# A change to a kernel

A Trainium2 kernel in raw Bass. Each change is traced through the code before it is run; then its result is given, and at the end why.

## The inputs

From the reference program:

~~~python
D_MODEL = 1024
BATCH = 1
SEQ = 256
DEPTH = 2
N_BRANCH = 4
BRANCH_W = 256
GM_GROUPS = 4
GM_CHUNK = 128
GM_GD = BRANCH_W // GM_GROUPS
POOL_WINDOWS = (2, 4, 8, 16)
POOL_GD = BRANCH_W // len(POOL_WINDOWS)
ATT_HEADS = 4
ATT_HD = BRANCH_W // ATT_HEADS
IDX_HEADS = 4
IDX_HD = 32
TOPK_MAX = 256
Q_BLOCK = 128
REL_BUCKETS = 32
REL_MAX_DIST = 128
CONV_K = 31
D_FF = 2816
EPS = 1e-6
IN_SIZES = (2 * BRANCH_W, BRANCH_W, BRANCH_W, BRANCH_W, BRANCH_W, IDX_HEADS * IDX_HD, IDX_HD, IDX_HEADS, 2 * BRANCH_W, N_BRANCH * D_MODEL)
IN_COLS = 2 * BRANCH_W + 4 * BRANCH_W + IDX_HEADS * IDX_HD + IDX_HD + IDX_HEADS + 2 * BRANCH_W + N_BRANCH * D_MODEL
HEAD_DIM = 64
ROPE_DIM = HEAD_DIM // 4
ROPE_THETA = 500000.0
NEG_INF = -1e30
RMS_EPS = 1e-6
NSA_HEADS = 4
NSA_CMP_LEN = 32
NSA_CMP_STRIDE = 16
NSA_CMP_HIDDEN = 128
NSA_SEL_LEN = 64
NSA_SEL_TOPK = 16
NSA_WINDOW = 512
NSA_FORCE_SCORE = 1e4
DIL_PATTERNS = ((128, 1), (512, 4), (2048, 16))
DIL_HEADS_PER_GROUP = 2
def setup_inputs(seed=0):
    out = dict(first_inputs(seed))
    for name, value in second_inputs(seed + 1).items():
        if name != "x":
            out[name + "_2"] = value
    return out
def setup_inputs(seed=0):
    import zlib
    import numpy as np
    out = dict(_drawn_inputs(seed))
    spreads = {}
    factors = {'gm_v_g': 3.156,
     'conv_b': 2.726,
     'conv_ln_b': 4.887,
     'ada_b_2': 5.201,
     'norm_g_2': 6.042,
     'nsa_cmp_pe_2': 8.0,
     'nsa_cmp_w1_2': 2.702,
     'fox_f_bias_2': 3.029}
    for name, (base, spread) in spreads.items():
        noise = np.random.default_rng([zlib.crc32(name.encode()), seed]).standard_normal(out[name].shape)
        drawn = base * np.exp(spread * noise) if base else spread * noise
        out[name] = jnp.asarray(drawn.astype(out[name].dtype))
    for name, factor in factors.items():
        out[name] = (out[name] * factor).astype(out[name].dtype)
    return out
~~~

## The kernel

This version passes the check below. Parts that the changes do not touch are left out, as marked.

~~~python
from contextlib import ExitStack
from dataclasses import dataclass
import numpy as np
import concourse.bass as bass
from concourse import mybir
F32 = mybir.dt.float32
F32R = mybir.dt.float32r
ALU = mybir.AluOpType
ACT = mybir.ActivationFunctionType
AX = mybir.AxisListType
P = 128
D = 1024
C = D // P
T = 256
FF = 2816
NG = FF // T
DEPTH = 2
RING = 3
UNITS = 33
SLOT = 2096
# ... lines 21 to 31 stand in the diff
COLS2 += [[(652 + 256 * i, 256)] for i in range(3)]
COLS2 += [[(1420 + 256, 128), (2572 + 256, 134)], [(448, 64), (576, 76)]]
COLS2 += [[(1804 + 256 * i, 256)] for i in range(3)] + [None, None]
COLS2 += [[(2962 + 256 * i, 256)] for i in range(12)]
V1_PS, V1_CB, V1_LG, V1_LB, V1_DW, V1_N = 0, 2, 4, 6, 8, 70
# ... lines 37 to 39 left out
SIDE2 = {3: ["rope2"], 4: ["rope3"], 5: ["dup", "rope4"], 6: ["rope5"], 7: ["rope6"],
         8: ["qk d0"], 9: ["qk d1", "ke"], 10: ["qk d2"], 11: ["lf"], 12: ["fox"], 13: ["tr d0", "hid"],
         14: ["pv d0", "tr d1", "hidt"], 15: ["w2", "pv d1", "tr d2", "cqk"], 16: ["pv d2", "ctr", "qk s0"], 17: ["qk w0"],
         18: ["tr s0", "qk s1"], 19: ["cpv 0", "pv s0", "tr w0", "qk w1"], 20: ["pv w0", "tr s1", "qk f0"],
# ... lines 44 to 52 stand in the diff
    block: int
    l: int
    kind: str
    @property
# ... lines 57 to 66 left out
def ada_first(key):
    total = 0
    for k, bodies in ADA_BODIES.items():
# ... lines 70 to 99 left out
    def done(self, who, what):
        names = self.order.setdefault(who, {})
        assert (self.stage, what) not in names, (self.stage, what)
        names[self.stage, what] = len(names) + 1
        self.newest[who] = what, self.stage
        return 1
    def at(self, who, what, stage=None):
        return 1 if self.known is None else self.known[who][stage or self.stage, what]
def spread(ap, at, n):
    dims = [list(d) for d in ap.ap]
    dims.insert(at, [0, n])
    return bass.AP(ap.tensor, ap.offset, dims)
def window(ap, dims):
    return bass.AP(ap.tensor, ap.offset, [list(ap.ap[0])] + [list(d) for d in dims])
def program(nc, known, i, out):
    m = Counts(known)
    at, done = m.at, m.done
    with ExitStack() as ctx:
# ... lines 118 to 132 left out
        def place(where, *shape):
            size = int(np.prod(shape))
            a = used[where] + (used["shared"] if where != "shared" else 0)
            used[where] += size
            assert used["shared"] + max(used["block1"], used["block2"]) <= 21700
            v = arena[:, a:a + size]
            if len(shape) == 2:
                v = v.rearrange("p (a b) -> p a b", b=shape[1])
            if len(shape) == 3:
                v = v.rearrange("p (a b c) -> p a b c", b=shape[1], c=shape[2])
            return v
# ... lines 144 to 152 left out
        vec = place("shared", P)
# ... lines 154 to 162 left out
        G = place("block1", 32, T)
        P1 = place("block1", 4, CAUSAL)
        CA = P1[:, 0:2, 0:T]
        SG = P1[:, 2:4, 0:T]
        TB = place("block1", 4, CAUSAL)
        UT = place("block1", 2, T)
        PZ = place("block1", 2, 16 + T)
        SC = place("block1", 2, 16 + T)
        WK = place("block1", 2, 16 + T)
        PD = place("block1", 2, T)
        WI = place("block1", 2, 4)
# ... lines 174 to 180 stand in the diff
        WST = place("block1", 4, P)
        PW = place("block1", 2, 64)
        RC = place("block1", 2, T)
        GB = place("block1", 2, P)
        BG = place("block1", T)
        ms = place("block1", 8)
        BT = place("block1", 2, T)
# ... lines 188 to 203 left out
        NQ = place("block2", 2, T)
        KVC = place("block2", 16 + T)
        KSW = G2[:, 8, :]
        KSD = place("block2", 2, T)
        VSW = place("block2", 2, 140)
        DQK = place("block2", 6, T)
# ... lines 210 to 243 left out
        ps = ctx.enter_context(nc.psum_tensor("ps", [P, 8, 512], F32))
# ... lines 245 to 263 left out
        pe_done, act_done, dve_done, pool_done = sem("pe_done"), sem("act_done"), sem("dve_done"), sem("pool_done")
# ... lines 265 to 369 left out
        def _(pool):
# ... lines 371 to 374 left out
            def inverse_root(what, dst, src):
                pool.wait_ge(dve_done, at("dve", what.replace("r", "v", 1)))
                nc.gpsimd.tensor_tensor(dst, src, neg_half[:, 0:src.shape[1]], ALU.pow).then_inc(pool_done, done("pool", what))
# ... lines 378 to 404 left out
            def load_vrow(block, l):
                def rows(dst, src):
                    pool.dma_start(dst, src).then_inc(vrow_in, 16)
                if block == 1:
                    for name, row in (("pool_scale", V1_PS), ("conv_b", V1_CB), ("conv_ln_g", V1_LG), ("conv_ln_b", V1_LB)):
                        rows(vrow[row:row + 2], i[name][l].rearrange("(c p) -> c p", p=P))
                    rows(vrow[V1_DW:V1_N], i["conv_dw"][l].rearrange("j (c p) -> (j c) p", p=P))
# ... lines 412 to 423 left out
            def scale_group(p_tile, g, slot):
                pool.wait_ge(dve_done, at("dve", f"factor {g}"))
                for e in range(2):
                    for t, (o, w) in enumerate(SPAN):
# ... lines 428 to 445 stand in the diff
                if s.index:
                    pool.wait_ge(dve_done, at("dve", "hg 1 1", s.before))
                    load_post(s)
                pool.wait_ge(dve_done, at("dve", "n 1 1", s.before))
                if s.kind == "f1":
                    load_pre(s.index + 1)
                    if s.block == 1:
                        if s.l:
                            pool.wait_ge(act_done, at("act", "vec", "10f1"))
# ... lines 455 to 463 left out
                        nc.gpsimd.memset(CH[:, :, 0:30], 0.0).then_inc(pool_done, done("pool", "pads"))
                    else:
# ... lines 466 to 469 left out
                        for part in (KEH, KEL):
                            nc.gpsimd.tensor_copy(part, window(zero[:, 0:1], [[0, 32], [0, 32]]))
                        nc.gpsimd.memset(KVC[:, T:T + 16], 0.0).then_inc(pool_done, done("pool", "pads"))
                else:
# ... lines 474 to 478 left out
                    else:
                        if s.block == 1:
                            pool.wait_ge(act_done, at("act", "vec", "11f1"))
# ... lines 482 to 505 left out
            def mix(s):
                norm_tile(s.before, 1)
                m.stage = s.key
                for u in range(OUT1):
# ... lines 510 to 517 stand in the diff
                            for g in range(3):
                                scale_group(P2, g, g)
                        elif work[:2] == "qk" and work[3] != "d":
                            g = GROUPS2.index(work[3:])
                            scale_group(P2, g, g % 3)
                    if s.block == 1 and u in (BR1 + 1, BR1 + 2):
                        k = u - BR1
                        for b in range(4):
                            pair = slice(2 * b, 2 * b + 2)
                            pool.wait_ge(dve_done, at("dve", f"gated {k}" if b == 3 else f"gated {k} {b}"))
                            if k == 2:
                                pool.wait_ge(pool_done, at("pool", f"sum 1 {b}"))
                            nc.gpsimd.tensor_tensor(T8[:, pair, :], (G if k == 1 else T8)[:, pair, :], G[:, 8 * k + 2 * b:8 * k + 2 * b + 2, :],
                                                    ALU.add).then_inc(pool_done, done("pool", f"sum {k} {b}"))
                    if s.block == 2 and u == BR2 + 2:
                        for b in range(4):
                            pair = slice(2 * b, 2 * b + 2)
                            pool.wait_ge(dve_done, at("dve", "gated 1" if b == 3 else f"gated 1 {b}"))
                            nc.gpsimd.tensor_tensor(T8[:, pair, :], G2[:, pair, :], G2[:, 16 + 2 * b:18 + 2 * b, :],
                                                    ALU.add).then_inc(pool_done, done("pool", f"sum 1 {b}"))
                    if u == BR1 + (1 if s.block == 1 else 3):
                        pool.wait_ge(pool_done, at("pool", "sum 1 3"))
# ... lines 540 to 548 left out
            nc.gpsimd.memset(eps, EPS).then_inc(pool_done, done("pool", "eps"))
            nc.gpsimd.memset(neg_half, -0.5).then_inc(pool_done, done("pool", "neg_half"))
            nc.gpsimd.memset(mean_w, 1.0 / 256).then_inc(pool_done, done("pool", "mean_w"))
# ... lines 552 to 557 left out
            pool.wait_ge(pool_done, at("pool", "neg_half"))
# ... lines 559 to 582 left out
        def _(act):
            def split_hi(s, u):
                n = s.base + u
                act.wait_ge(raw_ready[n % RING], 32 * (n // RING + 1))
                if n >= RING:
                    act.wait_ge(unit_used, n - RING + 1)
                for dst, src in split_pieces(s, u, n % RING, hi):
                    last = nc.scalar.activation(dst, src, ACT.Copy)
                last.then_inc(hi_ready, 1)
# ... lines 592 to 618 left out
            def normed(s, t):
                m.stage = s.key if s else "setup"
                scale = 32.0 if STAGES[s.index + 1 if s else 0].block == 1 else 1.0
                for a in range(2):
                    act.wait_ge(pe_done, at("pe", f"tn {t} {a}"))
                    turned = ps[:, 4 + 2 * t + a, :].rearrange("p (c k) -> p c k", c=4)
                    nc.scalar.activation(NH[:, 4 * a:4 * a + 4, tile_of(t)], turned, ACT.Copy, scale=scale).then_inc(act_done, done("act", f"nh {t} {a}"))
# ... lines 626 to 631 left out
            def hidden(g, t):
                act.wait_ge(pe_done, at("pe", f"tr {g} {t}"))
                k = 2 * (g % 2)
                nc.scalar.activation(BH[:, k:k + 2, tile_of(t)], ps[:, 2 + t, 0:T].rearrange("p (a k) -> p a k", a=2), ACT.Copy)\
                    .then_inc(act_done, done("act", f"bh {g} {t}"))
            def ffn(s):
# ... lines 638 to 645 stand in the diff
                m.stage = s.key
                hidden(0, 0)
                if s.index == 0:
# ... lines 649 to 652 left out
                split_hi(s, 3)
                silu(s, 0, 1)
                split_hi(s, 4)
                hidden(0, 1)
                split_hi(s, 5)
# ... lines 658 to 660 left out
                split_hi(s, 6)
                hidden(1, 1)
                split_hi(s, 7)
                for g in range(2, NG - 1):
                    split_hi(s, unit_a(g + 1))
                    if g == VEC_BODY and vec_of(s):
                        n = vec_of(s)[2]
                        act.wait_ge(pe_done, at("pe", "vec"))
                        nc.scalar.activation(vec[:, 0:n], ps[:, 3, 0:n], ACT.Copy).then_inc(act_done, done("act", "vec"))
# ... lines 670 to 702 left out
            def turned_out(g):
                act.wait_ge(pe_done, at("pe", f"tr {g}"))
# ... lines 705 to 707 left out
            def heads_out(name, chunk):
                act.wait_ge(pe_done, at("pe", f"pv {name}"))
                nc.scalar.activation(BH[:, chunk, :], ps[:, 7, 0:T], ACT.Copy).then_inc(act_done, done("act", f"bh {chunk}"))
            def evac1(s, u):
# ... lines 712 to 716 left out
                elif u == POOL_U:
                    act.wait_ge(pool_done, at("pool", "pads", m.stage[:2] + "f1"))
# ... lines 719 to 731 left out
                ins.then_inc(act_done, done("act", f"ev {u}"))
            def side1(s, work):
                if work == "gm1":
                    act.wait_ge(dve_done, at("dve", "b0"))
                    nc.scalar.activation(BH[:, 0:2, :], BT, ACT.Copy).then_inc(act_done, done("act", "bh b0"))
                elif work == "pool1":
                    act.wait_ge(pe_done, at("pe", "pw"))
                    act.wait_ge(dve_done, at("dve", "bl b0"))
                    for c in range(2):
                        ins = nc.scalar.activation(BT[:, c, :], ps[:, 3, T * c:T * c + T], ACT.Copy, scale=vec[:, V1_PS + c:V1_PS + c + 1])
                    ins.then_inc(act_done, done("act", "b1"))
                    act.wait_ge(act_done, at("act", "b1"))
                    nc.scalar.activation(BH[:, 2:4, :], BT, ACT.Copy).then_inc(act_done, done("act", "bh b1"))
                elif work[:3] == "idx":
                    t = int(work[4:])
                    o, w = SPAN[t]
                    act.wait_ge(pe_done, at("pe", work))
                    for h in range(4):
                        if h >= 2 or t:
                            act.wait_ge(dve_done, at("dve", f"score {t} {h - 2}" if h >= 2 else f"score 0 {h + 2}"))
                        nc.scalar.activation(REL[:, h % 2, 0:w], ps[:, 3 + h, 0:w], ACT.Relu, scale=32 ** -0.5)\
                            .then_inc(act_done, done("act", f"rel {t} {h}"))
                elif work == "ln1":
                    act.wait_ge(dve_done, at("dve", "xc"))
                    act.wait_ge(dve_done, at("dve", "bl b1"))
                    nc.scalar.activation(BT, ACC, ACT.Square).then_inc(act_done, done("act", "xcsq"))
                elif work == "ln2":
                    root("ln", 7, T)
                elif work == "ln3":
                    act.wait_ge(dve_done, at("dve", "lnx"))
                    for c in range(2):
                        ins = nc.scalar.activation(BT[:, c, :], ACC[:, c, :], ACT.Silu, bias=vec[:, V1_LB + c:V1_LB + c + 1],
                                                   scale=vec[:, V1_LG + c:V1_LG + c + 1])
                    ins.then_inc(act_done, done("act", "b3"))
                    act.wait_ge(act_done, at("act", "b3"))
                    nc.scalar.activation(BH[:, 6:8, :], BT, ACT.Copy).then_inc(act_done, done("act", "bh b3"))
                elif work[:2] == "tr":
                    turned_out(int(work[3:]))
                elif work[:2] == "pv":
                    heads_out(work[3:], 4 + int(work[3:]))
            def evac2(s, u):
# ... lines 773 to 799 left out
                ins.then_inc(act_done, done("act", f"ev {u}"))
            def side2(s, work):
                what, _, g = work.partition(" ")
# ... lines 803 to 805 left out
                elif work == "ke":
                    act.wait_ge(dve_done, at("dve", "ke"))
                    act.wait_ge(pool_done, at("pool", "pads", m.stage[:2] + "f1"))
# ... lines 809 to 846 left out
                elif what == "tr":
                    turned_out(GROUPS2.index(g))
                elif what == "pv" and g in CHUNK2:
                    heads_out(GROUPS2.index(g), CHUNK2[g])
            def exps(block, works):
                for work in works:
                    if work[:2] != "qk":
# ... lines 854 to 857 left out
                    else:
                        k = GROUPS2.index(work[3:])
                        softmax_exp(P2, k, k % 3)
                        if work == "qk d2":
# ... lines 862 to 865 left out
                    act.wait_ge(dve_done, at("dve", f"y {b}"))
                    nc.scalar.activation(NH[:, 2 * b:2 * b + 2, :], T8[:, 2 * b:2 * b + 2, :], ACT.Copy).then_inc(act_done, done("act", f"yh {b}"))
            def mix(s):
                p = STAGES[s.index - 1]
# ... lines 870 to 877 stand in the diff
                        split_hi(s, u + 2)
                        exps(s.block, side_work(s, u - 1))
                    (evac1 if s.block == 1 else evac2)(s, u)
                    for work in side_work(s, u):
                        settle()
                        (side1 if s.block == 1 else side2)(s, work)
                gated_parts()
                split_hi(s, OUT1 + 2)
                split_hi(s, OUT1 + 3)
                out_squares(s, 0)
                new_squares(s, 0)
                split_hi(STAGES[s.index + 1], 0)
                normed(s, 0)
            m.stage = "setup"
            new_squares(None, 0)
            split_hi(STAGES[0], 0)
# ... lines 894 to 898 left out
            normed(None, 0)
# ... lines 900 to 905 left out
        def _(dve):
            def mine(what):
                dve.wait_ge(dve_done, at("dve", what))
# ... lines 909 to 912 left out
            def split_lo(s, u):
                n = s.base + u
                dve.wait_ge(hi_ready, n + 1)
                for (dst, src), (part, _) in zip(split_pieces(s, u, n % RING, lo), split_pieces(s, u, n % RING, hi)):
                    last = nc.vector.tensor_tensor(dst, src, part.bitcast(F32), ALU.subtract)
                last.then_inc(lo_ready, 1)
# ... lines 919 to 923 left out
            def new_x(s, t):
# ... lines 925 to 940 left out
                if s.block == 1:
                    nc.vector.scalar_tensor_tensor(out=stat[:, t, 2:3], in0=stat[:, t, 0:1], scalar=D * EPS, in1=stat[:, t, 1:2],
                                                   op0=ALU.add, op1=ALU.add).then_inc(dve_done, done("dve", f"v1 {t}"))
                    dve.wait_ge(pool_done, at("pool", f"r1 {t}"))
                    mine(f"hg {t} 1")
                    nc.vector.scalar_tensor_tensor(out=X[:, t, :], in0=HN[:, t, :], scalar=stat[:, t, 3:4], in1=X[:, t, :],
                                                   op0=ALU.mult, op1=ALU.add).then_inc(dve_done, done("dve", f"x {t}"))
                else:
                    mine(f"hg {t} 1")
                    nc.vector.tensor_tensor(X[:, t, :], HN[:, t, :], X[:, t, :], ALU.add).then_inc(dve_done, done("dve", f"x {t}"))
            def mean_square_new(s, t):
                m.stage = s.key if s else "setup"
                dve.wait_ge(act_done, at("act", f"xsq {t}"))
                nc.vector.tensor_scalar(stat[:, t, 5:6], stat[:, t, 4:5], D * EPS, None, ALU.add).then_inc(dve_done, done("dve", f"v2 {t}"))
            def norm(s, t):
# ... lines 956 to 958 left out
                dve.wait_ge(pool_done, at("pool", f"r2 {t}"))
# ... lines 960 to 969 left out
                if shifted:
                    dve.wait_ge(shift_in, 16 * (k - STAGES_1 + 1))
                    for a, part in enumerate(parts):
                        mine(f"scaled {t} {a}")
                        nc.vector.tensor_tensor(HN[:, t, part], HN[:, t, part], row_shift[:, part], ALU.add).then_inc(dve_done, done("dve", f"n {t} {a}"))
# ... lines 975 to 1009 left out
            def layer_gains(l):
                dve.wait_ge(act_done, at("act", "vec"))
                nc.vector.tensor_tensor(modl, mods[:, 72 * l:72 * l + 72], vec[:, V2_B:V2_PE], ALU.add).then_inc(dve_done, done("dve", "modl"))
# ... lines 1013 to 1083 left out
            def inverse_root(name, v, plus, r, root, step):
# ... lines 1085 to 1087 left out
                nc.vector.scalar_tensor_tensor(out=step, in0=v, scalar=plus, in1=r, op0=ALU.add, op1=ALU.mult).then_inc(dve_done, done("dve", name + " vr"))
# ... lines 1089 to 1097 left out
            def negated_logits(p_tile, g, slot, masks, by_head=None):
                dve.wait_ge(pe_done, at("pe", f"qk {g}"))
                if by_head is None:
                    take_wait()
                else:
                    for e in range(2):
                        last = nc.vector.tensor_tensor(p_tile[:, 2 * slot + e, :], ps[:, 3 + e, 0:CAUSAL], by_head(e), ALU.add)
# ... lines 1105 to 1107 left out
                for e in range(2):
                    for t, (o, w) in enumerate(SPAN):
# ... lines 1110 to 1112 left out
                        last = nc.vector.tensor_tensor_reduce(v, scores, masks(e)[:, o:o + w], -0.125, 3e38, ALU.add, ALU.min, NM[:, g, k:k + 1])
# ... lines 1114 to 1124 left out
                dve.wait_ge(act_done, at("act", f"bh {chunk}"))
                nc.vector.tensor_tensor(BL[:, chunk, :], ps[:, 7, 0:T], BH[:, chunk, :].bitcast(F32), ALU.subtract)\
                    .then_inc(dve_done, done("dve", f"bl {chunk}"))
            def branch_rest(k):
# ... lines 1129 to 1135 stand in the diff
                    take_wait()
                    for t in range(2):
                        last = nc.vector.tensor_tensor_reduce(PD[:, t, :], VG[:, t, :], VG[:, t, :], 1.0, 0.0, ALU.mult, ALU.add, ms[:, t:t + 1])
                    last.then_inc(dve_done, done("dve", "gm sum"))
                    mine("gm sum")
                    nc.vector.tensor_scalar(ms[:, 0:2], ms[:, 0:2], 1.0 / 256, EPS, ALU.mult, ALU.add).then_inc(dve_done, done("dve", "gm v"))
                    dve.wait_ge(pe_done, at("pe", "wsT"))
                    nc.vector.tensor_tensor(WST, ps[:, 3, :].rearrange("p (g t) -> p g t", g=4), spread(tri[:, 0:P], 1, 4), ALU.mult)\
                        .then_inc(dve_done, done("dve", "WST"))
                    dve.wait_ge(pool_done, at("pool", "gm r"))
# ... lines 1146 to 1149 left out
                elif work == "gm1":
                    dve.wait_ge(pe_done, at("pe", "mixed"))
                    for c in range(2):
                        last = nc.vector.tensor_tensor(BT[:, c, :].rearrange("p (a t) -> p a t", a=2), ps[:, 3, T * c:T * c + T].rearrange("p (a t) -> p a t", a=2),
                                                       spread(GB[:, c, :], 1, 2), ALU.add)
                    last.then_inc(dve_done, done("dve", "mixed"))
                    mine("mixed")
                    dve.wait_ge(act_done, at("act", f"ev {U_GATE}"))
                    nc.vector.tensor_tensor(BT, BT, UT, ALU.mult).then_inc(dve_done, done("dve", "b0"))
                    branch_rest(0)
                elif work == "pool0":
                    dve.wait_ge(act_done, at("act", f"ev {POOL_U}"))
                    A, B, n = SC, WK, 16 + T
                    for k, (dst, src, w, c) in enumerate(((A, PZ, 1, 0), (B, A, 2, 0), (A, B, 4, 1), (B, A, 8, 1))):
                        lo_x = 2 * w - 1
                        nc.vector.tensor_tensor(dst[:, c:2, lo_x:n], src[:, c:2, lo_x:n], src[:, c:2, lo_x - w:n - w], ALU.add)\
# ... lines 1166 to 1172 left out
                    nc.vector.tensor_tensor(PD, PD, PZ[:, :, 16:n], ALU.subtract).then_inc(dve_done, done("dve", "pd"))
                elif work == "pool1":
                    branch_rest(1)
                elif what == "idx":
                    t = int(g)
                    o, w = SPAN[t]
                    for h in range(4):
                        dve.wait_ge(act_done, at("act", f"rel {t} {h}"))
                        if h == 0:
                            if t == 0:
                                mine("pd")
                            ins = nc.vector.tensor_scalar(SCf[:, o:o + w], REL[:, 0, 0:w], WI[:, t, 0:1], None, ALU.mult)
                        else:
                            mine(f"score {t} {h - 1}")
                            ins = nc.vector.scalar_tensor_tensor(out=SCf[:, o:o + w], in0=REL[:, h % 2, 0:w], scalar=WI[:, t, h:h + 1],
                                                                 in1=SCf[:, o:o + w], op0=ALU.mult, op1=ALU.add)
                        ins.then_inc(dve_done, done("dve", f"score {t} {h}"))
                    mine(f"score {t} 3")
                    nc.vector.tensor_tensor(WKf[:, o:o + w], SCf[:, o:o + w], causal[:, o:o + w], ALU.add).then_inc(dve_done, done("dve", f"scores {t}"))
                elif work == "convh":
                    dve.wait_ge(act_done, at("act", f"ev {CONV_G}"))
                    dve.wait_ge(pool_done, at("pool", "pads", m.stage[:2] + "f1"))
                    nc.vector.tensor_tensor(CH[:, :, 30:30 + T], CA, SG, ALU.mult).then_inc(dve_done, done("dve", "convh"))
                elif what == "top":
# ... lines 1197 to 1207 left out
                    if j == 7:
                        mine("taken 7")
                        nc.vector.tensor_scalar(SM, WKf[:, 0:CAUSAL], -2e38, NEG, ALU.is_ge, ALU.mult).then_inc(dve_done, done("dve", "not taken"))
# ... lines 1211 to 1233 stand in the diff
                elif work == "ln2":
                    mean_square("ln", 7, T)
                    nc.vector.tensor_tensor(ACC, ACC, spread(rms[:, 1, :], 1, 2), ALU.mult).then_inc(dve_done, done("dve", "lnx"))
                elif work == "ln3":
                    branch_rest(3)
                elif what == "qk":
                    k = int(g)
                    negated_logits(P1, k, k, lambda e: SM, lambda e: TB[:, 2 * k + e, :])
                elif what == "pv":
                    heads_rest(4 + int(g))
            def side2(s, work):
                what, _, g = work.partition(" ")
                if work[:4] == "rope":
                    u = int(work[4:])
                    dve.wait_ge(pe_done, at("pe", f"swap {u}"))
                    nc.vector.tensor_tensor(RT[:, 0], Z[:, u % 2], spread(ROPE[:, 0, :], 1, 2), ALU.mult)
                    nc.vector.tensor_tensor(RT[:, 1], ps[:, 4, :].rearrange("p (a t) -> p a t", a=2), spread(ROPE[:, 1, :], 1, 2), ALU.mult)\
                        .then_inc(dve_done, done("dve", f"parts {u}"))
                    mine(f"parts {u}")
                    if u == KV_U:
                        nc.vector.tensor_tensor(KVC[0:64, 0:T], RT[0:64, 0, 0, :], RT[0:64, 1, 0, :], ALU.add)
                        nc.vector.tensor_copy(KVC[64:128, 0:T], Z[64:128, u % 2, 0, :])
                        ins = nc.vector.tensor_tensor(KSW, RT[:, 0, 1, :], RT[:, 1, 1, :], ALU.add)
                    else:
                        dst = NQ if u == NQ_U else DQK[:, 2 * (u - DQK_U):2 * (u - DQK_U) + 2, :]
                        ins = nc.vector.tensor_tensor(dst, RT[:, 0], RT[:, 1], ALU.add)
                    ins.then_inc(dve_done, done("dve", f"rope {u}"))
                    mine(f"rope {u}")
                elif work == "ke":
                    dve.wait_ge(pool_done, at("pool", "pads", m.stage[:2] + "f1"))
# ... lines 1264 to 1271 left out
                elif work == "lf":
                    dve.wait_ge(act_done, at("act", f"ev {DVF_U}"))
                    nc.vector.tensor_tensor(LF[:, :, 0:6], FL[:, :, 0:6], spread(FB[:, 0:6], 1, 2), ALU.add).then_inc(dve_done, done("dve", "fx"))
                    dve.wait_ge(act_done, at("act", "fexp"))
                    nc.vector.tensor_scalar(LE[:, :, 0:6], LE[:, :, 0:6], 1.0, None, ALU.add).then_inc(dve_done, done("dve", "fexp1"))
# ... lines 1277 to 1285 left out
                elif work == "cqk":
# ... lines 1287 to 1294 left out
                    nc.vector.tensor_tensor(PC, PC, spread(CN[:, 0, :], 2, 16), ALU.subtract).then_inc(dve_done, done("dve", "cnm"))
# ... lines 1296 to 1301 left out
                    nc.vector.tensor_reduce(CN[:, 1, :], PC, AX.X, ALU.add).then_inc(dve_done, done("dve", "csum"))
# ... lines 1303 to 1310 left out
                    nc.vector.tensor_tensor(PC, PC, spread(CN[:, 2, :], 2, 16), ALU.mult).then_inc(dve_done, done("dve", "pc"))
# ... lines 1312 to 1328 left out
            def factors(block, works):
                for work in works:
# ... lines 1331 to 1342 left out
                    elif g == "d2":
# ... lines 1344 to 1350 left out
                        nc.vector.tensor_tensor(de, spread(D4[:, 0, :], 1, 3), nm, ALU.subtract).then_inc(dve_done, done("dve", "dmax"))
# ... lines 1352 to 1354 left out
                        nc.vector.tensor_tensor(D4[:, 1, :], DE[:, 1, 0:4], DE[:, 1, 4:8], ALU.add).then_inc(dve_done, done("dve", "dsum0"))
                        mine("dsum0")
                        nc.vector.tensor_tensor(D4[:, 1, :], D4[:, 1, :], DE[:, 1, 8:12], ALU.add).then_inc(dve_done, done("dve", "dsum"))
# ... lines 1358 to 1363 left out
            def gated(gates, n, last, sum_before):
# ... lines 1365 to 1368 left out
                for b in range(4):
# ... lines 1370 to 1372 left out
                    if last:
                        mine(f"gated {n}" if b == 3 else f"gated {n} {b}")
                        dve.wait_ge(pool_done, at("pool", f"{sum_before} {b}"))
                        y = T8[:, 2 * b:2 * b + 2, :]
                        nc.vector.tensor_tensor(y, y, gates[:, 2 * b:2 * b + 2, :], ALU.add).then_inc(dve_done, done("dve", f"y {b}"))
                        if b:
                            rest(b - 1)
                        if b == 3:
                            rest(3)
            def mix(s):
# ... lines 1383 to 1392 stand in the diff
                        gated(G2[:, 16:24, :], 1, False, None)
                    if u:
# ... lines 1395 to 1403 stand in the diff
                    if s.block == 2 and u == BR2:
                        gated(G2[:, 0:8, :], 0, False, None)
                    if s.block == 2 and u == BR2 + 2:
                        gated(G2[:, 8:16, :], 2, True, "sum 1")
                split_lo(s, OUT1 + 2)
                split_lo(s, OUT1 + 3)
# ... lines 1410 to 1412 left out
                split_lo(STAGES[s.index + 1], 0)
# ... lines 1414 to 1418 left out
            split_lo(STAGES[0], 0)
# ... lines 1420 to 1423 left out
        def _(pe):
# ... lines 1425 to 1460 left out
            def turn_hidden(g, t):
# ... lines 1462 to 1466 left out
                last.then_inc(pe_done, done("pe", f"tr {g} {t}"))
# ... lines 1468 to 1556 left out
            def extras(s, g):
# ... lines 1558 to 1564 left out
                if g == VEC_BODY and vec_of(s):
# ... lines 1566 to 1568 left out
                    nc.tensor.transpose(ps[:, 3, 0:n], vrow[0:n, :], ident[0:n, 0:n]).then_inc(pe_done, done("pe", "vec"))
# ... lines 1570 to 1573 left out
            def extras_kept(s, g, t):
                if t == 0 and ada_at(s.key, g - 1) is not None:
                    pe.wait_ge(dve_done, at("dve", f"mods {ada_at(s.key, g - 1)}"))
                if t == 1 and g == VEC_BODY and vec_of(s):
                    pe.wait_ge(act_done, at("act", "vec"))
                if t == 1 and g == ROWS_BODY and rows_of(s) is not None:
                    pe.wait_ge(act_done, at("act", "gain rows"))
            def scores(g, q, k, free):
# ... lines 1582 to 1587 left out
                last.then_inc(pe_done, done("pe", f"qk {g}"))
            def turned(p_tile, g, slot, free):
                pe.wait_ge(pool_done, at("pool", f"p {g}"))
# ... lines 1591 to 1595 left out
                last.then_inc(pe_done, done("pe", f"tr {g}"))
            def values(g, v, first, last_one, free):
# ... lines 1598 to 1604 left out
                last.then_inc(pe_done, done("pe", f"pv {g}"))
            def unit1(stage, u):
# ... lines 1607 to 1609 left out
                if 3 <= u < BR1:
                    pe.wait_ge(act_done, at("act", f"ev {u - 3}"))
# ... lines 1612 to 1619 left out
                else:
                    if u == BR1:
                        pe.wait_ge(dve_done, at("dve", "bl 5"))
                    if u == BR1 + 1:
                        pe.wait_ge(act_done, at("act", f"ev {BR1 - 1}"))
                    branch_unit(s, u - BR1, [(0, 2 * (u - BR1)), (1024, 2 * (u - BR1) + 1)], True, True).then_inc(unit_used, 1)
# ... lines 1626 to 1643 left out
            def side1(s, work):
                what, _, g = work.partition(" ")
                if work == "gm0":
# ... lines 1647 to 1649 left out
                elif work == "gm1":
# ... lines 1651 to 1657 left out
                elif work == "pool1":
                    pe.wait_ge(dve_done, at("dve", "pd"))
                    take_wait()
                    for k in range(4):
                        rows = slice(64 * (k % 2), 64 * (k % 2) + 64)
                        last = nc.tensor.matmul(ps[rows, 3, T * (k // 2):T * (k // 2) + T], PW[rows, k // 2, :], PD[rows, k // 2, :],
                                                start=True, stop=True)
                    last.then_inc(pe_done, done("pe", "pw"))
# ... lines 1666 to 1679 stand in the diff
                elif work == "ln2":
                    pe.wait_ge(act_done, at("act", "xcsq"))
                    for c in range(2):
                        last = nc.tensor.matmul(ps[:, 7, T:2 * T], mean_w, BT[:, c, :], start=c == 0, stop=c == 1)
                    last.then_inc(pe_done, done("pe", "ln stat"))
                elif what == "qk":
                    k = int(g)
                    scores(k, QT[:, k, :], KT[:, k, :], (dve_done, at("dve", f"nm {k - 1}")) if k else (act_done, at("act", "rel 1 3")))
                elif what == "tr":
                    k = int(g)
                    turned(P1, k, k, (act_done, at("act", f"pt {k - 1}")) if k else None)
                elif what == "pv":
# ... lines 1692 to 1694 left out
            def unit2(stage, u):
# ... lines 1696 to 1698 left out
                if 3 <= u < BR2:
                    before = u - 2 if u == W1_U else u - 3
                    pe.wait_ge(act_done, at("act", "hid" if before in (W1_U, W1_U + 1) else f"ev {before}"))
# ... lines 1702 to 1720 left out
                elif u == BR2 + 1:
                    pe.wait_ge(act_done, at("act", f"ev {BR2 - 1}"))
# ... lines 1723 to 1727 left out
            def side2(s, work):
                what, _, g = work.partition(" ")
                if work[:4] == "rope":
                    u = int(work[4:])
                    pe.wait_ge(act_done, at("act", f"ev {u}"))
# ... lines 1733 to 1787 left out
                elif what == "qk":
                    k, j = GROUPS2.index(g), int(g[1])
                    qk = {"d": lambda: (DQK[:, j, :], DQK[:, 3 + j, :]), "s": lambda: (NQ[:, j, :], KSD[:, 0, :]),
# ... lines 1791 to 1863 left out
            pe.wait_ge(pool_done, at("pool", "mean_w"))
# ... lines 1865 to 1900 left out
    both = np.concatenate([half, half], 1)
# ... lines 1902 to 1912 left out
    ins = {n: nc.dram_tensor(f"in_{n}", s, mybir.dt.float32, kind="ExternalInput").ap() for n, s in shapes.items()}
# ... lines 1914 to 1926 left out
~~~

## The check

Each version is built for the chip and then run in the instruction-level simulator with its race detector on. The run must end, and the outputs must be finite and agree with the reference within bounds. A version can fail by a data race, a semaphore race, a deadlock, NaN or inf, wrong values, a read of memory that it has not written, or a refusal by the build. The simulator fills memory that was never written with NaN and refuses most reads of bytes that still belong to an earlier tile.

## Change 1, to the kernel above

~~~diff
--- before.py
+++ after.py
@@ -21,11 +21,10 @@
 EPS = 1e-6
 NEG = -1e30
 TAKEN = -3e38
-POOL_TAPS = 13
 CAUSAL = P + T
 SPAN = ((0, P), (P, T))
-V_GATE, V_U, U_GATE, POOL_U, Q_U, K_U, IDX_U, CONV_A, CONV_G, GATES1, BR1, OUT1 = 0, 1, 2, 3, 4, 5, 6, 7, 8, 9, 25, 29
-COLS1 = [(256, 256), (1280, 256), (0, 256), (512, 256), (768, 256), (1024, 256), (1536, 164), (1700, 256), (1956, 256)]
+V_GATE, V_U, CONV_A, CONV_G, U_GATE, POOL_U, IDX_U, Q_U, K_U, GATES1, BR1, OUT1 = 0, 1, 2, 3, 4, 5, 6, 7, 8, 9, 25, 29
+COLS1 = [(256, 256), (1280, 256), (1700, 256), (1956, 256), (0, 256), (512, 256), (1536, 164), (768, 256), (1024, 256)]
 COLS1 += [(2212 + 256 * i, 256) for i in range(16)]
 DV_U, FV_U, NQ_U, KV_U, DQK_U, DVF_U, VG_U, FQK_U, W1_U, GATES2, BR2, OUT2 = 0, 1, 2, 3, 4, 7, 8, 9, 12, 14, 26, 29
 COLS2 = [[(1420, 256)], [(2572, 256)], [(0, 256)], [(256, 192), (512, 64)]]
@@ -44,9 +43,11 @@
          21: ["cpv 1", "pv s1", "tr w1", "qk f1"], 22: ["pv w1", "tr f0", "qk f2"], 23: ["pv f0", "tr f1"],
          24: ["pv f1", "tr f2"], 25: ["pv f2"]}
 CHUNK2 = {"w0": 0, "w1": 1, "d2": 2, "f0": 3, "f1": 4, "f2": 5}
-SIDE1 = {2: ["gm0"], 3: ["gm1"], 4: ["pool0"], 5: ["pool1"], 7: ["idx 0"], 8: ["idx 1"], 9: ["convh"],
-         **{10 + j: [f"top {j}", f"tap {j}"] for j in range(8)},
-         18: ["qk 0"], 19: ["ln1"], 20: ["tr 0", "qk 1"], 21: ["ln2"], 22: ["pv 0", "tr 1"], 23: ["pv 1", "ln3"]}
+SIDE1 = {2: ["gm0"], 4: ["convh", "taps"], 5: ["gm1", "taps"], 6: ["pool0"], 7: ["pool1", "taps"], 8: ["idx 0", "taps"], 9: ["idx 1", "taps"],
+         **{10 + j: [f"top {j}", "taps"] for j in range(8)},
+         18: ["qk 0", "taps"], 19: ["ln1"], 20: ["tr 0", "qk 1"], 21: ["ln2"], 22: ["pv 0", "tr 1"], 23: ["pv 1", "ln3"]}
+TAPS = 31
+TAPS_AT = {4: 2, 5: 1, 7: 3, 8: 3, 9: 2, 10: 2, 11: 2, 12: 3, 13: 2, 14: 2, 15: 3, 16: 2, 17: 2, 18: 2}
 @dataclass(frozen=True)
 class Stage:
     index: int
@@ -174,7 +175,7 @@
         M8 = place("block1", 2, 8)
         REL = UT
         CH = place("block1", 2, 30 + T)
-        ACC = PD
+        ACC = place("block1", 2, T)
         SM = place("block1", CAUSAL)
         WS = place("block1", 4, P)
         QKI = WS.rearrange("p g t -> p (g t)").rearrange("p (a t) -> p a t", a=2)
@@ -428,18 +429,6 @@
                         v = p_tile[:, 2 * slot + e, o:o + w]
                         last = nc.gpsimd.tensor_tensor(v, v, window(FAC[:, g, 2 * e + t:2 * e + t + 1], [[0, w]]), ALU.mult)
                 last.then_inc(pool_done, done("pool", f"p {g}"))
-            def conv_tail():
-                pool.wait_ge(dve_done, at("dve", "convh"))
-                for tap in range(31 - POOL_TAPS, 31):
-                    first = tap == 31 - POOL_TAPS
-                    w = spread(vec[:, V1_DW + 2 * tap:V1_DW + 2 * tap + 2], 2, T)
-                    if tap > 32 - POOL_TAPS:
-                        pool.wait_ge(pool_done, at("pool", f"tap {tap - 1}"))
-                    nc.gpsimd.tensor_tensor(BT if first else REL, CH[:, :, tap:tap + T], w, ALU.mult)\
-                        .then_inc(pool_done, done("pool", f"tap {tap}" if first else f"part {tap}"))
-                    if not first:
-                        pool.wait_ge(pool_done, at("pool", f"part {tap}"))
-                        nc.gpsimd.tensor_tensor(BT, BT, REL, ALU.add).then_inc(pool_done, done("pool", f"tap {tap}"))
             def ffn(s):
                 norm_tile(s.before, 1)
                 m.stage = s.key
@@ -510,8 +499,6 @@
                     for work in side_work(s, u):
                         if work == "gm0" and s.block == 1:
                             inverse_root("gm r", ms[:, 4:6], ms[:, 0:2])
-                        elif work == "convh":
-                            conv_tail()
                         elif s.block == 1 and work[:2] == "qk":
                             scale_group(P1, int(work[3:]), int(work[3:]))
                         elif work == "qk d2":
@@ -638,8 +625,8 @@
                 p = STAGES[s.index - 1] if s.index else None
                 split_hi(s, 1)
                 out_squares(p, 1)
+                split_hi(s, 2)
                 new_squares(p, 1)
-                split_hi(s, 2)
                 m.stage = s.key
                 silu(s, 0, 0)
                 normed(p, 1)
@@ -870,8 +857,8 @@
                 split_hi(s, 1)
                 out_squares(p, 1)
                 new_squares(p, 1)
+                normed(p, 1)
                 split_hi(s, 2)
-                normed(p, 1)
                 m.stage = s.key
                 for u in range(OUT1):
                     if u:
@@ -1129,7 +1116,7 @@
                 dve.wait_ge(act_done, at("act", f"bh b{k}"))
                 nc.vector.tensor_tensor(BL[:, 2 * k:2 * k + 2, :], BT, BH[:, 2 * k:2 * k + 2, :].bitcast(F32), ALU.subtract)\
                     .then_inc(dve_done, done("dve", f"bl b{k}"))
-            def side1(s, work):
+            def side1(s, u, work):
                 what, _, g = work.partition(" ")
                 if work == "gm0":
                     dve.wait_ge(act_done, at("act", f"ev {V_GATE}"))
@@ -1211,23 +1198,18 @@
                         mine("not taken")
                         nc.vector.tensor_tensor(SM, SM, causal, ALU.add).then_inc(dve_done, done("dve", "SM"))
                         mine("SM")
-                elif what == "tap":
-                    j = int(g)
-                    n = 31 - POOL_TAPS
-                    for tap in range(n * j // 8, n * (j + 1) // 8):
-                        mine(f"tap {tap - 1}" if tap else "convh")
+                elif what == "taps":
+                    passed = sum(n for v, n in TAPS_AT.items() if v < u)
+                    for tap in range(passed, passed + TAPS_AT[u]):
                         for c in range(2):
+                            mine(f"tap {tap - 1} {c}" if tap else "convh")
                             w = vec[:, V1_DW + 2 * tap + c:V1_DW + 2 * tap + c + 1]
                             if tap == 0:
-                                last = nc.vector.tensor_scalar(ACC[:, c, :], CH[:, c, 0:T], w, vec[:, V1_CB + c:V1_CB + c + 1], ALU.mult, ALU.add)
+                                ins = nc.vector.tensor_scalar(ACC[:, c, :], CH[:, c, 0:T], w, vec[:, V1_CB + c:V1_CB + c + 1], ALU.mult, ALU.add)
                             else:
-                                last = nc.vector.scalar_tensor_tensor(out=ACC[:, c, :], in0=CH[:, c, tap:tap + T], scalar=w,
-                                                                      in1=ACC[:, c, :], op0=ALU.mult, op1=ALU.add)
-                        last.then_inc(dve_done, done("dve", f"tap {tap}"))
-                    if j == 7:
-                        mine(f"tap {n - 1}")
-                        dve.wait_ge(pool_done, at("pool", "tap 30"))
-                        nc.vector.tensor_tensor(ACC, ACC, BT, ALU.add).then_inc(dve_done, done("dve", "conv"))
+                                ins = nc.vector.scalar_tensor_tensor(out=ACC[:, c, :], in0=CH[:, c, tap:tap + T], scalar=w,
+                                                                     in1=ACC[:, c, :], op0=ALU.mult, op1=ALU.add)
+                            ins.then_inc(dve_done, done("dve", f"tap {tap} {c}"))
                 elif work == "ln1":
                     dve.wait_ge(pe_done, at("pe", "lnmean"))
                     nc.vector.tensor_tensor(ACC, ACC, spread(ps[:, 7, 0:T], 1, 2), ALU.subtract).then_inc(dve_done, done("dve", "xc"))
@@ -1383,10 +1365,10 @@
                 p = STAGES[s.index - 1]
                 split_lo(s, 1)
                 new_x(p, 1)
-                split_lo(s, 2)
                 mean_square_new(p, 1)
                 norm(p, 1)
                 normed_rest(p, 1)
+                split_lo(s, 2)
                 m.stage = s.key
                 for u in range(OUT1):
                     if s.block == 2 and u == BR2 + 2:
@@ -1395,9 +1377,12 @@
                         split_lo(s, u + 2)
                         factors(s.block, side_work(s, u - 1))
                     for work in side_work(s, u):
-                        if work[:3] not in ("top", "tap"):
+                        if work[:3] != "tap":
                             settle()
-                        (side1 if s.block == 1 else side2)(s, work)
+                        if s.block == 1:
+                            side1(s, u, work)
+                        else:
+                            side2(s, work)
                     if s.block == 1 and u >= BR1:
                         k = u - BR1
                         gated(G[:, 8 * k:8 * k + 8, :], k, k == 3, "sum 2")
@@ -1666,14 +1651,14 @@
                 elif what == "idx":
                     t = int(g)
                     o, w = SPAN[t]
-                    pe.wait_ge(act_done, at("act", f"ev {IDX_U}" if t == 0 else "rel 0 3"))
+                    pe.wait_ge(act_done, at("act", "b1" if t == 0 else "rel 0 3"))
                     for h in range(4):
                         rows = slice(32 * h, 32 * h + 32)
                         last = nc.tensor.matmul(ps[:, 3 + h, 0:w], QKI[rows, 0, P * t:P * t + P], QKI[rows, 1, 0:w], start=True, stop=True,
                                                 tile_position=(32 * h, 0))
                     last.then_inc(pe_done, done("pe", work))
                 elif work == "ln1":
-                    pe.wait_ge(dve_done, at("dve", "conv"))
+                    pe.wait_ge(dve_done, at("dve", f"tap {TAPS - 1} 1"))
                     for c in range(2):
                         last = nc.tensor.matmul(ps[:, 7, 0:T], mean_w, ACC[:, c, :], start=c == 0, stop=c == 1)
                     last.then_inc(pe_done, done("pe", "lnmean"))
~~~

### Trace

1. Hunks in order.
- Header: `POOL_TAPS` goes; units are renumbered (CONV_A 2, CONV_G 3, U_GATE 4, POOL_U 5, IDX_U 6, Q_U 7, K_U 8); `COLS1` is permuted.
- `SIDE1`, `TAPS`, `TAPS_AT`: side work moves, the convolution becoming "taps" at 4, 5 and 7 to 18.
- `ACC`: own block1 space instead of `PD`, 512 floats more.
- Pool: `conv_tail` (BT, REL, CH, "tap n", "part n") and its call go.
- ACT `ffn`: `split_hi(s, 2)` before `new_squares`. ACT `mix`: `normed(p, 1)` before `split_hi(s, 2)`.
- DVE `side1`: takes `u`; all 31 taps with increments "tap k c"; "conv" goes.
- DVE `mix`: `split_lo(s, 2)` after `normed_rest`; the settle test and call change.
- PE: idx 0 waits "b1"; ln1 waits "tap 30 1".

2. Do columns still meet their names? V_GATE 256, V_U 1280, CONV_A 1700, CONV_G 1956, U_GATE 0, POOL 512, IDX 1536 (164 wide), Q 768, K 1024: each name keeps its old start and width, and unit 6 is still the narrow one. The bodies of `evac1` and `unit1` are mostly left out, so a positional test such as a comparison with U_GATE cannot be excluded. The visible branch uses a name, `elif u == POOL_U`.

3. Tap counts by hand. `passed` sums entries below u. u=4: 0, taps 0 to 1. u=5: tap 2. u=7: 3 to 5. u=8: 6 to 8. u=9: 9 to 10. u=12: passed 15, taps 15 to 17. u=15: passed 22, taps 22 to 24. u=18: passed 29, taps 29 to 30. The total is 31. Unit 6 has neither "taps" nor an entry, so `TAPS_AT[u]` never misses. The last name is "tap 30 1", exactly `f"tap {TAPS - 1} 1"`.

4. Do taps read ordered data? Tap 0 waits `mine("convh")`; later taps wait `mine(f"tap {tap - 1} {c}")`. The Trainium skill's VectorE page says a DRAIN does not make a same-engine read-after-write safe, so these waits matter; each half of ACC has one. Tap 0 writes all of `ACC[:, c, :]` from `CH[:, c, 0:T]`, whose first 30 columns are zeroed by "pads" and whose rest is convh's. Tap 30 reads columns 30 to 285, inside 286. convh waits both `ev {CONV_G}` and "pads".

5. Is `vec` ready at unit 4? It is written by `nc.scalar.activation(vec[:, 0:n]...)` in an ffn stage, with its "vec" increment before later ACT increments. convh waits "ev 3", later on strict-FIFO ACT, so the count covers it. Two SBUF operands start at partition 0 and the pointer scalars are [P,1]: legal on VectorE.

6. Side dependencies. convh at 4 needs CONV_A 2 and CONV_G 3; gm1 at 5 needs UT from unit 4; pool0 at 6 needs PZ from unit 5; idx at 8 needs QKI from unit 6; qk 0 at 18 needs units 7 and 8. Every producer is earlier by at least one unit.

7. UT doubles as REL. ACT writes UT at ev 4; DVE reads it in `tensor_tensor(BT, BT, UT...)`, "b0". ACT writes REL in idx 0 at 8. Can REL land before b0 reads? ACT passed `act.wait_ge(dve_done, at("dve", "bl b0"))` in pool1 at 7, and bl b0 follows b0 on DVE. That wait orders it.

8. Bank 3 holds wsT, mixed, pw, then idx 0. DVE reads mixed before "pd", which PE's pool1 waits. ACT reads pw in "b1". idx 0 used to rely on "ev 6" coming after b1; now ev 6 is at unit 6 while b1 is at 7, so the old wait would race. The new wait on "b1" covers bank 3 and, through ACT's earlier increments, ev 6's QKI. idx 1 waits "rel 0 3", after all four reads. qk 0 keeps "rel 1 3".

9. QKI shares WS, read by the wsT transposes at gm0, unit 2; ev 6 waits a unit whose matmuls follow on PE. MATMULs complete in order, per the skill's TensorE page. SC and WK become SCf and WKf after `mine("pd")`. CA and SG sit in P1, first reused by negated logits at 18, which on DVE come after its own wait on "convh" at tap 0.

10. BT: gm1 writes, `bh b0` and `bl b0` read, ACT's b1 write waits bl b0, and ln1's Square waits "bl b1" and "xc". With Pool gone from BT, no other writer remains between. xc waits lnmean, which waits tap 30 1, so all ACC updates are counted. The next layer's tap 0 comes after ev 3 on ACT, behind ln3's read of ACC.

11. Removed names: "conv", "tap n" on Pool and on DVE, and "part n". Visible waits on these were in the Pool, DVE and PE lines that changed. A stale wait in an omitted line cannot be checked. "taps" against other string tests: Pool looks for "gm0" and "qk"; ACT for "tr", "pv", "idx" and exact names; `exps` for "qk"; none matches "ta". PE's `what` branches skip it too. DVE's test is now `work[:3] != "tap"`, which "taps" does not meet, so it does not settle. "top" now settles; the body of `settle` is left out.

12. Moved splits: can they deadlock? `split_hi(s, 2)` waits unit_used at least s.base, meaning the previous stage's last unit. `out_squares(p, 1)`, just before it in ffn, already concerns that stage's outputs. In mix, ACT does normed, then hi 2; DVE does normed_rest, then lo 2, which waits hi 2. normed waits "tn 1 a", whose PE transposes need DVE's norm, which now precedes lo 2. A cycle needs PE to use unit 2 before tn 1. PE's mix order is left out; the `act.wait_ge(pe_done, at("pe", f"tn {t} {a}"))` chain itself shows no unit-2 dependency. On ACT, splits for units 0 and 1 stay in front of the chain, so token-tile work on those is unaffected.

13. Loop progress at 5 to 9: DVE gm1 waits PE mixed, ACT bh b0 waits b0, DVE bl b0 waits bh b0. PE pw waits pd from 6; ACT b1 waits pw; idx follows. Taps wait only on DVE itself. No visible ring closes.

14. Space: ACC adds 2 KiB per partition in block1. The assertion limit of 21700 takes the larger of block1 and block2, and several placements are left out, so the total cannot be formed. Since `place` asserts at build, excess would be a refusal. Moving later block1 buffers by 512 changes aliases with block2; the waits in the stages between likely order them.

15. Weighing: no certain fault appears. The remaining possibilities, in order, are a PE order that needs unit 2 before tn 1, a positional test in omitted lines, and the space assertion. The riskiest new access is idx 0's write of bank 3 behind pool1's ACT read, closed by the wait on "b1"; the PE wait on "tap 30 1" closes ACC. The forecast is that the version passes.

Verdict before the run: it passes the check (chance of passing: 83 in 100).

### Result

The version passed the check. It also gave the right result on a Trainium2 chip.

## Why change 1 passed

A near version failed with a data race:

~~~text
PsumBankConflict: PSUM bank conflict (core 0): PE WRITE(ps) and the earlier Activation READ(ps) both use PSUM bank 3, partitions 0-31, and nothing orders them: the earlier instruction is Activation instruction #125 and engine PE is only synchronized with Activation instructions through #121.
Prior Instruction I-2075 : ACT Activation out=[dt.float32@arena_set+20983:[[21700, 128], [1, 256]]] in=[dt.float32@ps_set+1792:[[4096, 128], [1, 256]], 0, dt.float32@arena_set+1812:[[21700, 128], [1, 1]], 0] func=ActivationFunctionType.Copy  update:S[act_done]++1
[cut]
~~~

From that version to this one:

~~~diff
--- before.py
+++ after.py
@@ -1652,5 +1652,5 @@
                     t = int(g)
                     o, w = SPAN[t]
-                    pe.wait_ge(act_done, at("act", f"ev {IDX_U}" if t == 0 else "rel 0 3"))
+                    pe.wait_ge(act_done, at("act", "b1" if t == 0 else "rel 0 3"))
                     for h in range(4):
                         rows = slice(32 * h, 32 * h + 32)
~~~

The place most at risk is PSUM bank 3. `pool1` writes its product to `ps[rows, 3, ...]`, and ACT copies it out in two `ACT.Copy` activations counted by "b1". `idx 0` then writes `ps[:, 3 + h, 0:w]`, starting at bank 3.

In the earlier passing kernel `pool1` stood at unit 5 and IDX_U was 6, so on ACT "ev 6" came after "b1" and waiting for it covered the read. Change 1 moves `pool1` to 7 and `idx 0` to 8 while IDX_U stays 6, so "ev 6" now comes before "b1". The name in PE's `pe.wait_ge(act_done, ...)` is therefore replaced: `"b1" if t == 0` makes PE wait for the later read, and also for "ev 6".

The near version keeps `f"ev {IDX_U}"`. Its message names an Activation read at `ps_set+1792`, which is 3 × 512 + 256: bank 3, the c = 1 copy of `pool1`. PE was synchronized only through #121, and the read is #125. The PE write is likely `idx 0`, since only that wait differs.

The rule is in the message and the PSUM page: two engines on one bank and quadrant must be ordered. The page measured such a collision as an error on the chip; no chip run of the near version is shown.

The trace in hindsight. The forecast was right, and by the real cause. Step 8 decided it: it saw that "the old wait would race" and that the wait on "b1" covers bank 3, just what the near run shows. The recount agrees: 31 taps, the last named "tap 30 1", 512 more floats for ACC, column 285 inside 286.

Steps 2, 11, 12 and 14 rested on left-out lines: positional tests in `evac1` and `unit1`, stale waits, PE's order in mix, and the space total. The pass settles the build's space assertion, and shows that the build and the simulator met no missing name, no cycle and no wrong column. The stated right result on a chip bears out the values there.

To carry over. When side work moves to other units, check each PSUM bank it reuses: a wait on the count of another instruction of the reading engine protects a read only if that instruction still comes after the read on that engine.
